# A change to a kernel

A Trainium2 kernel in raw Bass. Each change is traced through the code before it is run; then its result is given, and at the end why.

## The inputs

From the reference program:

~~~python
D_MODEL = 2048
BATCH = 1
SEQ = 256
DEPTH = 1
DEC_BATCH = 8
DEC_SEQ = 8
PAST_LEN = 2048
PAGE_SIZE = 128
MIX_WIDTH = D_MODEL // 2
RWKV_HEAD_DIM = 64
RWKV_HEADS = MIX_WIDTH // RWKV_HEAD_DIM
DECAY_RANK = 64
AAA_RANK = 64
GATE_RANK = 128
SGU_CHUNK = 128
SGU_GROUPS = 8
SGU_GROUP_DIM = MIX_WIDTH // SGU_GROUPS
XATTN_HEADS = 4
XATTN_HEAD_DIM = MIX_WIDTH // XATTN_HEADS
MEM_LEN = 256
N_BRANCH = 3
D_FF = 11 * D_MODEL // 4
CONV_WIDTH = 3
RMS_EPS = 1e-6
LN_EPS = 1e-5
GN_EPS = 64e-5
N_SHIFT = 3 * MIX_WIDTH + DECAY_RANK + AAA_RANK + GATE_RANK
N_IN = N_SHIFT + 2 * MIX_WIDTH + MIX_WIDTH + N_BRANCH * D_MODEL
kernel_name = 'rwkv7_sgu_memxattn_gated_hybrid_step'
_drawn_inputs = setup_inputs
def setup_inputs(seed: int = 0) -> dict:
    key = jax.random.key(seed)
    ks = iter(jax.random.split(key, 48))
    f32 = jnp.float32
    L, D, W, F2 = DEPTH, D_MODEL, MIX_WIDTH, 2 * D_FF
    nrm = lambda shape, s: jax.random.normal(next(ks), shape, f32) * s
    gain = lambda shape: 1.0 + nrm(shape, 0.05)
    return {
        'x_prompt': nrm((BATCH, SEQ, D), 1.0),
        'x_sample': nrm((DEC_BATCH, DEC_SEQ, D), 1.0),
        'mem_prompt': nrm((BATCH, MEM_LEN, D), 1.0),
        'state_wkv': nrm((L, DEC_BATCH, RWKV_HEADS, RWKV_HEAD_DIM, RWKV_HEAD_DIM), 0.3),
        'state_shift': nrm((L, DEC_BATCH, N_SHIFT), 1.0),
        'cache_mem_k': nrm((L, DEC_BATCH, MEM_LEN, XATTN_HEADS, XATTN_HEAD_DIM), 1.0),
        'cache_mem_v': nrm((L, DEC_BATCH, MEM_LEN, XATTN_HEADS, XATTN_HEAD_DIM), 1.0),
        'state_ffn_conv': nrm((L, DEC_BATCH, CONV_WIDTH - 1, F2), 1.0),
        'g_pre_mix': gain((L, D)),
        'w_in': nrm((L, D, N_IN), D ** -0.5),
        'mu_shift': jax.random.uniform(next(ks), (L, N_SHIFT), f32),
        'w0': jax.random.uniform(next(ks), (L, W), f32, -5.0, -0.5),
        'w_decay': nrm((L, DECAY_RANK, W), DECAY_RANK ** -0.5),
        'a0': nrm((L, W), 0.5),
        'w_aaa': nrm((L, AAA_RANK, W), AAA_RANK ** -0.5),
        'w_gate': nrm((L, GATE_RANK, W), GATE_RANK ** -0.5),
        'k_k': 0.85 + nrm((L, W), 0.05),
        'k_a': gain((L, W)),
        'r_k': nrm((L, RWKV_HEADS, RWKV_HEAD_DIM), 0.1),
        'lnx_w': gain((L, W)),
        'lnx_b': nrm((L, W), 0.02),
        'sgu_g': gain((L, W)),
        'sgu_b': nrm((L, W), 0.02),
        'w_s': nrm((L, SGU_GROUPS, SGU_CHUNK, SGU_CHUNK), SGU_CHUNK ** -0.5),
        'b_s': 1.0 + nrm((L, SGU_GROUPS, SGU_CHUNK), 0.1),
        'g_mem': gain((L, D)),
        'w_mem_k': nrm((L, D, W), D ** -0.5),
        'w_mem_v': nrm((L, D, W), D ** -0.5),
        'w_branch': nrm((L, N_BRANCH, W, D), W ** -0.5),
        'w_out': nrm((L, D, D), D ** -0.5),
        'g_post_mix': gain((L, D)),
        'g_pre_ffn': gain((L, D)),
        'w_up': nrm((L, D, F2), D ** -0.5),
        'conv_w': nrm((L, CONV_WIDTH, F2), CONV_WIDTH ** -0.5),
        'conv_b': nrm((L, F2), 0.02),
        'w_down': nrm((L, D_FF, D), D_FF ** -0.5),
        'g_post_ffn': gain((L, D)),
    }
def setup_inputs(seed=0):
    import zlib
    import numpy as np
    out = dict(_drawn_inputs(seed))
    spreads = {}
    factors = {'lnx_b': 6.371, 'sgu_b': 2.835, 'conv_b': 3.433}
    for name, (base, spread) in spreads.items():
        noise = np.random.default_rng([zlib.crc32(name.encode()), seed]).standard_normal(out[name].shape)
        drawn = base * np.exp(spread * noise) if base else spread * noise
        out[name] = __import__('jax').numpy.asarray(drawn.astype(out[name].dtype))
    for name, factor in factors.items():
        out[name] = (out[name] * factor).astype(out[name].dtype)
    return out
~~~

## The kernel

This version passes the check below. Parts that the changes do not touch are left out, as marked.

~~~python
from contextlib import ExitStack, contextmanager
import concourse.bass as bass
from concourse import mybir
F32 = mybir.dt.float32
F32R = mybir.dt.float32r
ALU = mybir.AluOpType
ACT = mybir.ActivationFunctionType
AX_X = mybir.AxisListType.X
ds = bass.ds
P = 128
D = 2048
KD = D // P
TP, NB, TB = 256, 8, 8
TS = NB * TB
T = TP + TS
# ... lines 16 to 21 left out
CH = 64
NCK = TP // CH
NC = NCK + 1
# ... lines 25 to 48 left out
for _name, _n in PARAMS:
    COL[_name] = _at
    _at += _n // P
NPRM = _at
class Prog:
    def __init__(self, eng, sem, own):
        self.eng, self.sem, self.own, self.n, self.k, self.i = eng, sem, own, {}, {}, 0
    def value(self, name):
# ... lines 57 to 59 left out
    def do(self, ins, name=None):
# ... lines 61 to 63 left out
        self.eng.wait_ge(self.sem(name), self.value(name))
    @contextmanager
    def loop(self, start, end, per):
        with self.eng.Fori(start, end) as i:
# ... lines 68 to 76 left out
        for m in per:
            self.n[m] = first[m] + per[m] * (end - start)
def hybrid_step(nc, A, O):
    ctx = ExitStack()
    with ctx:
        sems = {}
        def S(name):
            if name not in sems:
                sems[name] = ctx.enter_context(nc.semaphore(name))
            return sems[name]
# ... lines 87 to 113 left out
        bank = [ctx.enter_context(nc.psum_tensor(f"bank{i}", [P, 512], F32)) for i in range(8)]
# ... lines 115 to 140 left out
        def load_unit(sp, src, c, k=0, i=0):
            if c >= 2 or k:
                count = lin(c - 1, k, i)
                if k:
                    count = sp.to_reg(count)
# ... lines 146 to 195 left out
        def kv(w, k0, n0, nk=8, nn=256):
            return w.rearrange("(kt p) n -> p kt n", p=P)[:, k0:k0 + nk, ds(n0, nn) if not isinstance(n0, int) else slice(n0, n0 + nn)]
# ... lines 198 to 208 left out
        def pool_constants(pool, pp):
# ... lines 210 to 228 left out
            for h in range(2):
                r = slice(64 * h, 64 * h + 64)
# ... lines 231 to 238 left out
                keep(m_st[r, 0:NCK, :], ALU.is_gt, 0, [[0, NCK], [1, 64]], -1)
                keep(m_in[r, :, :], ALU.is_ge, 0, [[0, NC], [1, 64]], -1)
                mv = m_in[r, NCK, :].rearrange("p (b t) -> p b t", b=8)
                keep(mv, ALU.is_ge, 0, [[-8, 8], [0, 8]], 1)
                keep(m_st[r, NCK, :], ALU.is_gt, 0, [[1, 64]], -1)
                mv = m_st[r, NCK, :].rearrange("p (b t) -> p b t", b=8)
# ... lines 245 to 247 left out
            full(m_sc[:, 0:TP].rearrange("p (c t) -> p c t", c=NCK)[:, :, 0:1], 0.0)
# ... lines 249 to 251 left out
        def sp_memory(sp):
            for k in range(2):
                sp.dma_start(mem_tok[k], A["mem_prompt"][128 * k:128 * k + 128, :]).then_inc(S("mem_in"), 16)
        def sp_parameters_and_x(sp):
            row = 0
            for name, n in PARAMS:
                src = A[name].rearrange("(r p) -> r p", p=P)
# ... lines 259 to 265 left out
            shift = A["state_shift"].rearrange("b (j p) -> (b j) p", p=P)
            sp.dma_start(wk[:, 640:768], shift[0:P, :]).then_inc(S("par_in"), 16)
            sp.dma_start(wk[0:80, 768:896], shift[P:208, :]).then_inc(S("par_in"), 16)
            for k in range(2):
                sp.dma_start(x_tok[k], A["x_prompt"][128 * k:128 * k + 128, :]).then_inc(S("x_in"), 16)
            sp.dma_start(x_tok[2], A["x_sample"]).then_inc(S("x_in"), 16)
# ... lines 272 to 294 left out
        def entry_dve(dve, vv):
            vv.do(dve.memset(ss, 1.0), "rs_zero")
            dve.wait_ge(S("sum_mem"), 1)
            vv.do(dve.tensor_scalar(ss[:, 0:2], ss[:, 0:2], 1.0 / D, RMS_EPS, ALU.mult, ALU.add), "ms_ready")
            dve.wait_ge(S("rms_ready"), 1)
            vv.do(dve.reciprocal(rs[:, 0:2], rs[:, 0:2]))
            for j, tok in enumerate(mem_tok):
                vv.do(dve.tensor_scalar(tok, tok, rs[:, j:j + 1], None, ALU.mult), "tok_normed")
            dve.wait_ge(S("prm_ready"), 1)
            vv.do(dve.tensor_scalar(keep_mu[:, :], prm[:, COL["mu_shift"]:COL["mu_shift"] + KSH], -1.0, 1.0, ALU.mult, ALU.add))
            vv.do(dve.tensor_scalar(half_b[:, :], prm[:, COL["w0"]:COL["w0"] + 2 * KW + 1], 0.5, None, ALU.mult))
            dve.wait_ge(S("consts"), 1)
            vv.do(dve.tensor_tensor(m_id[:, :], ident[:, 0:64], ident[:, 64:128], ALU.add))
# ... lines 308 to 345 left out
        def mem_pe(pe):
            pe.wait_ge(S("mem_lo"), 8)
            for u in range(16):
# ... lines 349 to 357 left out
                for tt in range(2):
                    t = 2 * g + tt
                    if u % 4 == 0:
                        bank_free(pe, t)
                    for k in range(4):
                        kk, r = 4 * (u % 4) + k, slice(128 * tt, 128 * tt + 128)
# ... lines 364 to 387 left out
        def mem_dve(dve, vv):
# ... lines 389 to 391 left out
            for u in range(16):
                lo_unit(dve, u + 2)
                if u == 3:
                    dve.wait_ge(S("sum_x"), 1)
                    vv.do(dve.tensor_scalar(ss[:, 2:5], ss[:, 2:5], 1.0 / D, RMS_EPS, ALU.mult, ALU.add), "ms_ready")
# ... lines 397 to 407 left out
        def mem_pool(pool):
            for t in range(8):
                pool.wait_ge(S(f"tile_out{t % 4}"), t // 4 + 1)
                g, tt = t // 2, t % 2
                dst = O["mem_k"] if g < 2 else O["mem_v"]
                pool.dma_start(dst[128 * tt:128 * tt + 128, 512 * (g % 2):512 * (g % 2) + 512], mkv_stage[t % 4])\
# ... lines 414 to 430 left out
        ATT_P = [(f"ps{n}", f"pp{n}", f"po{n}") for n in range(8)]
# ... lines 432 to 437 left out
        for n, (ps_, pp_, po_) in enumerate(ATT_P):
# ... lines 439 to 443 left out
        for n in range(8):
            ORDER_RW += ([f"ps{n + 1}"] if n < 7 else []) + [f"pp{n}", f"po{n}"]
        ORDER_RW += ["wz", "wq"]
        AT_STEP, _n = {}, 0
        for name in ORDER_RW:
            _n += STEPS_RW.get(name, 0)
            AT_STEP[name] = _n
        ALL_W = 8 * UNITS_W
        assert AT_STEP["kt0"] >= 66 and _n <= ALL_W, (AT_STEP, ALL_W)
# ... lines 453 to 482 left out
        def beside_dve(dve):
            def unit(n):
                lo_unit(dve, U_W + n + 2)
            def group(g):
                for c in range(2) if g >= 4 else ():
# ... lines 488 to 490 left out
                    dve.scalar_tensor_tensor(out=rw[:, k, 1:TP], in0=bank[b][:, 0:TP - 1], scalar=mu, in1=rw[:, k, 1:TP],
                                             op0=ALU.mult, op1=ALU.add)
                    s8 = rw[:, k, TP:T].rearrange("p (b t) -> p b t", b=NB)
                    p8 = bank[b][:, TP:T].rearrange("p (b t) -> p b t", b=NB)
                    dve.scalar_tensor_tensor(out=s8[:, :, 1:TB], in0=p8[:, :, 0:TB - 1], scalar=mu, in1=s8[:, :, 1:TB],
                                             op0=ALU.mult, op1=ALU.add)
                    dve.scalar_tensor_tensor(out=s8[:, :, 0], in0=p8[:, :, 0], scalar=keep_mu[:, k:k + 1], in1=s8[:, :, 0],
                                             op0=ALU.mult, op1=ALU.add).then_inc(S(f"tile_out{b}"), 1)
            return Beside(2, unit, group)
        wa_in, sg = qr[:, 0:T], qr[:, T:2 * T]
        s0t = qr[:, 896:1408].rearrange("p (b v) -> p b v", b=NB)
        alm = qr[:, 1408:1920].rearrange("p (b t) -> p b t", b=NB)
        st_ = [qr[:, 1920 + 64 * c:1984 + 64 * c] for c in range(NCK)]
        zc = wk[:, 0:2 * T]
        zc3 = zc.rearrange("p (c k) -> p c k", c=NC)
        v_, alp, be, ka, rh, t_x, t_ad, t_bd, t_bo, t_rt, t_bk, ka_t, t_ck, bon = [wslot(n) for n in range(2, 16)]
        v_t, t_a2, t_b2, alp_t = v_, t_x, be, t_bo
        step_ = wk[:, 3584:3776]
        sam = wk[:, 8 * T:8 * T + 512].rearrange("p (b v) -> p b v", b=NB)
        vtm = wk[:, 8 * T + 512:8 * T + 1024].rearrange("p (b v) -> p b v", b=NB)
        y_, ym, ysq = t_x, zc[:, 0:T], zc[:, T:2 * T]
        cum, ldx, pt = be, ka, t_bk
        rk = t_bo
        kkv, av = rw[:, 24, 0:T], rw[:, 25, 0:T]
        sq = qr[:, 2316:2636]
        wlr = qr[:, 640:896]
        pend_p, pend_s = qr[:, 2176:2180], qr[:, 2180:2188]
        sp_out = qr[0:64, 2188:2316]
        s_out = zz[0:64, 640:1664]
# ... lines 520 to 527 stand in the diff
        OUT, OUT_A = {}, {}
        for _n in PR:
            if _n in ("vT", "kaT", "s0t", "alT", "tr0", "tr1"):
                OUT_A[_n] = len(OUT_A)
            elif _n not in ("z", "za", "g"):
                OUT[_n] = len(OUT)
        N_OUT, N_OUT_A = len(OUT), len(OUT_A)
        PS0, OUT0, OUT0_A = 3, 2, 1
        def pbank(name):
            return bank[6] if name == "g" else bank[RING[PR[name] % 3]]
        def shift_pool(pool):
            pool.wait_ge(S("shift_stage"), 2)
# ... lines 540 to 542 left out
        def wkv_pool(pool, pp):
            def load_low(j):
                n = slice(128 * j, 128 * j + 128)
                pool.dma_start(wlr[0:64, 0:128], A["w_decay"][:, n]).then_inc(S("pair_in"), 16)
                pool.dma_start(wlr[64:128, 0:128], A["w_aaa"][:, n]).then_inc(S("pair_in"), 16)
            def load_state(j):
                for h in range(2):
                    dst = s0raw.rearrange("v (b h k) -> v b h k", b=NB, h=2)[:, :, h, :]
                    pool.dma_start(dst, A["state_wkv"][:, 2 * j + h].rearrange("b v k -> v b k")).then_inc(S("pair_in"), 16)
            def load_gate(j):
                pool.dma_start(wlr[:, 128:256], A["w_gate"][:, 128 * j:128 * j + 128]).then_inc(S("gate_in"), 16)
# ... lines 554 to 560 left out
            for j in range(KW):
                pool.wait_ge(S("wkv_ps"), PS0 + NPR * j + PR["A"] + 1)
                load_low(min(j + 1, KW - 1))
                pool.wait_ge(S("wkv_ps"), PS0 + NPR * j + PR["s0t"] + 1)
# ... lines 565 to 569 left out
                pool.wait_ge(S("ring_out"), OUT0 + N_OUT * j + OUT["trp"] + 1)
# ... lines 571 to 578 left out
                if j == 3:
                    pool.wait_ge(S("parts"), parts_of(U_BR[1] - 1))
                    for n, dst in enumerate((bh, bl)):
                        pool.dma_start(dst[:, :, :].rearrange("p k t -> p (k t)"), A["sgu_parts"][n]).then_inc(S("sgu_back"), 16)
        def row_(tile):
            return rw[:, slice(tile, tile + 1) if isinstance(tile, int) else ds(tile, 1), 0:T].rearrange("p k t -> p (k t)")
        def prepare_kk(dve, vv, j):
            vv.do(dve.tensor_scalar(kkv, row_(j + 8), pcol("k_k", j), None, ALU.mult))
            vv.do(dve.tensor_tensor(sq, kkv, kkv, ALU.mult), "kk_sq")
        def prepare_logs(dve, vv, j):
            dve.wait_ge(S("low_out"), 2 * j + 2)
            vv.do(dve.tensor_scalar(ldx, ldx, -0.5 * C_DECAY, -0.5 * C_DECAY, ALU.mult, ALU.add))
            vv.do(dve.tensor_tensor_scan(cum, m_sc[:, :], ldx, 0.0, ALU.mult, ALU.add))
            vv.do(dve.tensor_tensor(ldx, cum, ldx, ALU.subtract), "logs")
            vv.do(dve.tensor_scalar(av, av, 0.5, 0.5, ALU.mult, ALU.add))
        def prepare_k(dve, vv, j, first=False):
            tmp = t_bd if first else row_(j + 15)
            vv.do(dve.tensor_scalar(tmp, av, -1.0, pcol("k_a", j), ALU.add, ALU.mult))
            vv.do(dve.scalar_tensor_tensor(out=row_(j + 8), in0=tmp, scalar=1.0, in1=row_(j + 8), op0=ALU.add, op1=ALU.mult))
# ... lines 598 to 602 left out
        def prepare_al(dve, vv, j):
            dve.wait_ge(S("exps"), 3 * (j + 1))
            vv.do(dve.scalar_tensor_tensor(out=alp, in0=kkv, scalar=-1.0, in1=ldx, op0=ALU.mult, op1=ALU.mult))
            vv.do(dve.tensor_copy(alm_own, alp[:, TP:T].rearrange("p (b t) -> p b t", b=NB)))
# ... lines 607 to 610 left out
        def prepare_rest(dve, vv, j):
            vv.do(dve.scalar_tensor_tensor(out=rk, in0=row_(j), scalar=pcol("r_k", j), in1=row_(j + 8), op0=ALU.mult,
                                           op1=ALU.mult), "rk_ready")
            vv.do(dve.tensor_copy(pend_p, pt[:, 0:TP].rearrange("p (c t) -> p c t", c=NCK)[:, :, CH - 1]))
            vv.do(dve.tensor_copy(pend_s, pt[:, TP:T].rearrange("p (b t) -> p b t", b=NB)[:, :, TB - 1]))
        alm_own = qr[:, 1408:1408 + 72 * NB].rearrange("p (b t) -> p b t", b=NB)[:, :, 0:TB]
        def wkv_start_dve(dve, vv, beside):
# ... lines 618 to 621 left out
            vv.do(dve.memset(alm, 0.0))
            vv.do(dve.memset(st_[0], 0.0), "ring_out")
# ... lines 624 to 628 left out
            vv.do(dve.tensor_scalar(sq, pbank("ssq")[:, 0:T], 1e-24, None, ALU.max), "ring_out")
            prepare_logs(dve, vv, 0)
            beside.due(AT_STEP["wq"] + 8)
            prepare_k(dve, vv, 0, True)
            beside.due(AT_STEP["wq"] + 12)
            prepare_norm(dve, vv, 0)
            prepare_al(dve, vv, 0)
            beside.due(AT_STEP["wq"] + 20)
            prepare_ops(dve, vv, 0)
            prepare_rest(dve, vv, 0)
            beside.due(10 ** 6)
# ... lines 640 to 646 stand in the diff
        UNIT_END = [next(p for p in range(NPR) if sum(STEPS.get(x, 0) for x in range(p + 1)) >= 8 * (j + 1)) for j in range(6)]
        def wkv_dve(dve, vv, n):
            u = U_BR[n]
            with vv.loop(4 * n, 4 * n + 4, PER_V) as i:
                def weights_low(j):
                    lo_unit(dve, u - 24 * n + j + 2, 6, i)
                def branch(g, c):
                    add_branch(dve, vv, n, g, c, i)
                def ps(name):
                    dve.wait_ge(S("wkv_ps"), PS0 + NPR * i + PR[name] + 1)
                def tt(o, a, b, op, sem=None):
                    vv.do(dve.tensor_tensor(o, a, b, op), sem)
                def masked(o, name, m, sem="ring_out"):
                    ps(name)
                    m = m[:, :, :] if len(m.shape) == 3 else bmid(m[:, :], NC)
                    tt(c5(o), c5(pbank(name)[:, 0:T]), m, ALU.mult, sem)
                def plain(o, name, n=T):
                    ps(name)
                    vv.do(dve.tensor_copy(o[:, 0:n], pbank(name)[:, 0:n]), "ring_out")
                def plus(o, name, n=T):
                    ps(name)
                    tt(o[:, 0:n], o[:, 0:n], pbank(name)[:, 0:n], ALU.add, "ring_out")
                def c3(ap):
                    return ap.rearrange("p (c t) -> p c t", t=CH)
                masked(t_ad, "A", m_ad)
                ps("bonus")
                tt(bon, pbank("bonus")[:, 0:T], row_(i + 16), ALU.mult, "ring_out")
                masked(t_bd, "B", m_bd, None)
                tt(c5(t_bo)[:, 0:NCK], c5(pbank("B")[:, 0:T])[:, 0:NCK], bmid(m_bo[:, :], NCK), ALU.mult, "ring_out")
                ps("beT")
                vv.do(dve.tensor_copy(zc3[:, :, 0:64], c5(pbank("beT")[:, 0:T])), "ring_out")
                ps("Cb")
                tt(zc3[:, :, 64:128], c5(pbank("Cb")[:, 0:T]), m_in[:, :, :], ALU.mult, "ring_out")
                tt(c5(t_rt), c5(t_ad), bmid(m_id[:, :], NC), ALU.add)
                plain(t_a2, "A2")
                plain(t_b2, "B2")
                masked(t_bk, "Bk", m_st)
                weights_low(0)
                plus(t_rt, "RT1")
# ... lines 686 to 691 stand in the diff
                plain(zc, "Z0", 512)
                ps("Z0s")
                vv.do(dve.tensor_copy(zc[:, 512:640], pbank("Z0s")[:, 0:128]), "ring_out")
# ... lines 695 to 702 stand in the diff
                ps("ssq")
# ... lines 704 to 711 stand in the diff
                tt(sam, bmid(t_x[:, TP:T], NB), bc(m_e8[:, :], HD), ALU.mult)
                tt(vtm, bmid(v_t[:, TP:T], NB), bc(m_e8[:, :], HD), ALU.mult, "sam_ready")
                def state(c):
                    ps(f"S{c}")
                    vv.do(dve.tensor_scalar(st_[c], pbank(f"S{c}")[:, 0:64], pend_p[:, c:c + 1], None, ALU.mult), "ring_out")
                state(0)
                prepare_k(dve, vv, i + 1)
                state(1)
                branch(0, 0)
                state(2)
                weights_low(3)
                ps("S4")
                tt(sam, pbank("S4")[:, :].rearrange("p (b v) -> p b v", b=NB), s0t, ALU.add)
                tt(sam, sam, bc(pend_s, HD), ALU.mult, "ring_out")
                state(3)
                branch(0, 1)
                ps("X")
                tt(t_x[:, 64:TP], t_x[:, 64:TP], pbank("X")[:, 0:192], ALU.add, "ring_out")
# ... lines 730 to 736 left out
                ps("g")
                vv.do(dve.scalar_tensor_tensor(out=bon, in0=bon, scalar=pcol("lnx_b", i), in1=bank[6][:, 0:T],
                                               op0=ALU.add, op1=ALU.mult))
                ps("mean")
                vv.do(dve.scalar_tensor_tensor(out=ym, in0=pbank("mean")[:, 0:T], scalar=-1.0 / HD, in1=y_,
                                               op0=ALU.mult, op1=ALU.add), "ring_out")
                tt(ysq, ym, ym, ALU.mult, "ym_sq")
                ps("trp")
                dve.wait_ge(S("state_free"), i + 1)
                vv.do(dve.tensor_copy(sp_out, pbank("trp")[0:64, 0:128]), "ring_out")
                vv.do(dve.scalar_tensor_tensor(out=ym, in0=ym, scalar=pcol("lnx_w", i), in1=bank[6][:, 0:T],
                                               op0=ALU.mult, op1=ALU.mult))
                ps("var")
                vv.do(dve.tensor_scalar(ysq, pbank("var")[:, 0:T], 1.0 / HD, GN_EPS, ALU.mult, ALU.add), "ring_out")
# ... lines 751 to 754 left out
                tt(ym, ym, ysq, ALU.mult)
                tt(row_(i), ym, bon, ALU.add, "gated_out")
# ... lines 757 to 759 left out
        PER_V = {"dve": 23, "kk_sq": 1, "logs": 1, "ring_out": N_OUT, "rk_ready": 1, "ops_ready": 1,
# ... lines 761 to 765 left out
        def prepare_act(act, aa, j, ps=None, beside=None):
            if beside:
                beside.before("wq")
            if ps:
                i = j - 1
                for name, dst, n in (("vT", v_t, T), ("kaT", ka_t, T), ("s0t", qr[:, 896:1408], 512), ("alT", alp_t, 192)):
                    ps(name)
                    aa.do(act.activation(dst[:, 0:n], pbank(name)[:, 0:n], ACT.Copy), "turned_out")
                ps("z")
            else:
                act.wait_ge(S("wkv_ps"), 1)
            aa.do(act.activation(ldx, pbank("z")[:, 0:T], ACT.Tanh, scale=0.5,
                                 bias=half_b[:, ds(j, 1) if ps else slice(0, 1)]), "low_out")
            if ps:
                ps("za")
            else:
                act.wait_ge(S("wkv_ps"), 2)
            aa.do(act.activation(av, pbank("za")[:, 0:T], ACT.Tanh, scale=0.5,
                                 bias=half_b[:, ds(j + 8, 1) if ps else slice(8, 9)]), "low_out")
# ... lines 785 to 790 left out
            if ps:
                act.wait_ge(S("ring_out"), OUT0 + N_OUT * (j - 1) + OUT["ssq"] + 1)
            else:
                act.wait_ge(S("ring_out"), 2)
# ... lines 795 to 797 left out
            if ps:
                ps("mean")
                act.wait_ge(S("ring_out"), OUT0 + N_OUT * j)
                aa.do(act.activation(ysq, ysq, ACT.Sqrt), "gn_sqrt")
                for m in range(2):
                    ps(f"tr{m}")
                    aa.do(act.activation(s_out[:, 512 * m:512 * m + 512], pbank(f"tr{m}")[0:64, :], ACT.Copy), "turned_out")
# ... lines 805 to 808 left out
        def wkv_act(act, aa, n):
            with aa.loop(4 * n, 4 * n + 4, {"low_out": 2, "exps": 3, "kk_root": 1, "v_copied": 1, "gn_sqrt": 1, "turned_out": N_OUT_A}) as i:
# ... lines 811 to 815 left out
                def ps(name):
                    stream(PR[name])
                    act.wait_ge(S("wkv_ps"), PS0 + NPR * i + PR[name] + 1)
                prepare_act(act, aa, i + 1, ps)
# ... lines 820 to 823 left out
        def wkv_start_pe(pe, steps):
            def products(n):
                for _ in range(n):
                    next(steps, None)
            products(STEPS_RW["wz"])
            pe.wait_ge(S("low_ready"), 1)
            pe.wait_ge(S("pair_in"), 64)
            for h, name in enumerate(("z", "za")):
                r = slice(64 * h, 64 * h + 64)
                pe.matmul(pbank(name)[:, 0:T], wlr[r, 0:128], wa_in[r, :], start=True, stop=True).then_inc(S("wkv_ps"), 1)
            products(STEPS_RW["wq"])
            pe.wait_ge(S("kk_sq"), 1)
            pe.matmul(pbank("ssq")[:, 0:T], blk[:, :], sq, start=True, stop=True).then_inc(S("wkv_ps"), 1)
            products(ALL_W)
            pe.wait_ge(S("low_out"), 2)
        def wkv_pe(pe, n):
            u, t = U_BR[n], T_BR[n]
            with pe.Fori(4 * n, 4 * n + 4) as i:
                done = [0]
                def stream():
                    for g in range(2):
                        cu, ct = u - 24 * n + 3 * g, t - 32 * n + 4 * g
                        yield from pe_group_steps(pe, cu, ct, ah, al_, 2, 6, 8, i)
                        if n == 0:
                            pe.wait_ge(S("heads_lo"), 4)
                        else:
                            pe.wait_ge(S("sgu_back"), 32)
                        yield from pe_group_steps(pe, cu + 2, ct + 2, bh, bl, 1, 6, 8, i)
                steps = stream()
                def wait(name, value):
                    value = pe.to_reg(value)
                    pe.wait_ge(S("low_ready"), 1)
                    pe.wait_ge(S(name), value)
                def begin(name, *needs):
                    p = PR[name]
                    assert p == done[0], name
                    for _ in range(STEPS.get(p, 0) - (Y_STEPS if name == "g" else 0)):
                        next(steps, None)
                    if p < 3:
                        wait("ring_out", OUT0 + N_OUT * i)
                        wait("turned_out", OUT0_A + N_OUT_A * i)
                    need = list(needs)
                    if p >= 3 and name != "g":
                        before = list(PR)[p - 3]
                        if before == "g":
                            before = list(PR)[p - 6]
                        if before in ("z", "za"):
                            wait("low_out", 2 * i + 3 + (before == "za"))
                        else:
                            need.append(before)
                    by_dve, by_act = [OUT[m] for m in need if m in OUT], [OUT_A[m] for m in need if m in OUT_A]
                    if by_dve:
                        wait("ring_out", OUT0 + N_OUT * i + 1 + max(by_dve))
                    if by_act:
                        wait("turned_out", OUT0_A + N_OUT_A * i + 1 + max(by_act))
                    return pbank(name)
                def end(ins):
# ... lines 881 to 889 stand in the diff
                def each(name, a, b, needs=(), n=NC):
                    o = begin(name, *needs)
                    for c in range(n):
                        s = slice(64 * c, 64 * c + 64)
                        last = heads(o[:, s], [(a[:, s], b[:, s])])
                    end(last)
                def turned(name, src, chunks=range(NC)):
                    o = begin(name)
                    for n, c in enumerate(chunks):
                        for h in range(2):
                            r = slice(64 * h, 64 * h + 64)
                            last = pe.matmul(o[r, 64 * n:64 * n + 64], src[r, 64 * c:64 * c + 64], m_id[r, :], start=True, stop=True)
                    end(last)
                def zb(c):
# ... lines 904 to 908 left out
                def apply(name, factor, chunks, *needs):
                    o = begin(name, *needs)
                    for n, c in enumerate(chunks):
                        last = heads(o[:, 128 * n:128 * n + 128], [(ch(factor, c), zc[:, 128 * c:128 * c + 128])])
                    end(last)
                o = begin("A")
                wait("ops_ready", i + 1)
                for c in range(NC):
                    s = slice(64 * c, 64 * c + 64)
                    last = heads(o[:, s], [(alp[:, s], be[:, s])])
                end(last)
                o = begin("bonus")
                wait("rk_ready", i + 1)
                end(pe.matmul(o[:, 0:T], blk[:, :], rk, start=True, stop=True))
                each("B", be, alp)
                turned("beT", be)
                each("Cb", be, rh)
                each("A2", t_bd, t_ad, ("Cb",))
                each("B2", t_ad, t_bd)
                each("Bk", ka, alp)
                wait("v_copied", i + 1)
                turned("vT", v_)
                each("RT1", t_b2, t_rt, ("B2",))
                each("B4", t_a2, t_b2)
                each("Ck", ka, rh)
                turned("kaT", ka)
                each("RT2", t_bd, t_rt, ("B4",))
                o = begin("s0t")
# ... lines 937 to 964 stand in the diff
                end(last)
                def state(c):
                    o = begin(f"S{c}", f"S{c - 1}" if c else "G")
                    end(heads(o[:, 0:64], [(zb(c), ch(t_x, c)), (ch(ka_t, c), ch(v_t, c))] + ([(ch(step_, c - 1), st_[c - 1])] if c else [])))
                state(0)
                state(1)
                state(2)
                o = begin("S4")
                wait("sam_ready", i + 1)
                end(heads(o[:, :], [(zb(NCK), sam.rearrange("p b v -> p (b v)")), (ch(ka_t, NCK), vtm.rearrange("p b v -> p (b v)"))]))
                state(3)
                o = begin("X", "S2")
                for c in range(1, NCK):
                    last = heads(ch(o, c - 1), [(ch(alp, c), st_[c - 1])])
                end(last)
                for _ in range(Y_STEPS):
                    next(steps, None)
                wait("ring_out", OUT0 + N_OUT * i + 1 + OUT["X"])
                wait("gated_out", i + 1)
                for c in range(NC):
                    terms = [(ch(t_x, c), zcb(c)), (ch(v_t, c), ch(t_ck, c))]
                    if 0 < c < NCK:
                        terms.append((st_[c - 1], ch(rh, c)))
                    heads(ch(bank[6], c), terms, stop=c < NCK, skip_group_check=c == NCK)
                for b in range(NB):
                    w = slice(TP + 8 * b, TP + 8 * b + 8)
                    last = heads(bank[6][:, w], [(s0t[:, b, :], rh[:, w])], start=False, stop=b == NB - 1, skip_group_check=True)
                last.then_inc(S("y_ps"), 1)
                o = begin("g")
                wait("y_out", i + 1)
                wait("gate_in", 16 * i + 16)
                end(pe.matmul(o[:, 0:T], wlr[:, 128:256], sg, start=True, stop=True))
                o = begin("mean")
                end(pe.matmul(o[:, 0:T], blk[:, :], y_, start=True, stop=True))
                def state_turned(m):
                    o = begin(f"tr{m}", "S4")
                    for b in range(4):
                        last = pe.transpose(o[0:64, 128 * b:128 * b + 128], sam[:, 4 * m + b, :], ident[:, :])
                    end(last)
                o = begin("trp", "S3")
                end(pe.transpose(o[0:64, 0:128], st_[3], ident[:, :]))
                o = begin("var")
                wait("ym_sq", i + 1)
                end(pe.matmul(o[:, 0:T], blk[:, :], ysq, start=True, stop=True))
# ... lines 1009 to 1013 left out
        def guv_pe(pe):
            def loop(a, b):
                with pe.Fori(a, b) as i:
# ... lines 1017 to 1022 left out
        def guv_act(act, aa):
# ... lines 1024 to 1031 left out
            with act.Fori(0, 2) as i:
                for g in range(2):
                    group(4, g, gv, 0, i)
            with act.Fori(2, 3) as i:
# ... lines 1036 to 1039 left out
            with act.Fori(3, 4) as i:
                for g in range(2):
                    group(4, g, gu, -8, i)
        def guv_dve(dve, vv):
            vv.do(dve.memset(q[:, :, T:XT_], 0.0), "q_pad")
            with dve.Fori(0, 2) as i:
# ... lines 1046 to 1049 left out
            vv.do(dve.tensor_reduce(v_mu, gv.rearrange("p k t -> p t k"), AX_X, ALU.add), "v_sum")
# ... lines 1051 to 1054 left out
            vv.do(dve.tensor_tensor(gv, gv, bmid(v_mu, KW), ALU.add), "v_centred")
            for u in range(U_GUQ + 12, U_GUQ + 16):
                if u == U_GUQ + 14:
                    dve.wait_ge(S("v_squares"), 1)
                    vv.do(dve.tensor_reduce(v_rs, sq_v.rearrange("p (k t) -> p t k", k=KW), AX_X, ALU.add), "v_sum")
# ... lines 1060 to 1067 left out
        def sgu_pool(pool):
            pool.wait_ge(S("xn_lo"), 4)
            pool.dma_start(ws_raw, A["w_s"].rearrange("g t s -> t g s")).then_inc(S("ws_in"), 16)
            pool.wait_ge(S("vt_out"), 6)
            pool.dma_start(O["sgu_v"], vtok[0:TS, 2, :]).then_inc(S("sguv_stored"), 16)
        def sgu_dve(dve, vv, beside):
# ... lines 1074 to 1077 left out
            vv.do(dve.tensor_scalar(v_rs, bank[5][:, 0:T], 1.0 / W, LN_EPS, ALU.mult, ALU.add), "v_var")
# ... lines 1079 to 1087 left out
            for k in range(KW):
                vv.do(dve.tensor_scalar(gv[:, k, :], gv[:, k, :], pcol("sgu_g", k), pcol("sgu_b", k), ALU.mult, ALU.add), "v_normed")
# ... lines 1090 to 1101 left out
        def sgu_act(act, aa, beside):
            b_s = A["b_s"].rearrange("(o g) t -> o g t", o=1)
# ... lines 1104 to 1123 left out
        def sgu_pe(pe, steps):
            def end(ins):
                ins.then_inc(S("sgu_ps"), 1)
# ... lines 1127 to 1131 left out
            end(pe.matmul(bank[5][:, 0:T], ones[:, :], v_rs, start=True, stop=True))
            pe.wait_ge(S("ws_in"), 16)
            for n in range(2):
                for k in range(4):
                    last = pe.transpose(bank[6 + n][:, 128 * k:128 * k + 128], ws_raw[:, 4 * n + k, :], ident[:, :])
                end(last)
            products("rep")
            pe.wait_ge(S("ws_out"), 2)
            end(pe.matmul(bank[4][0:TS, 0:64], rep8, ws_t[0:8, :, 0:8], start=True, stop=True))
            for f in range(6):
# ... lines 1142 to 1150 left out
                end(last)
# ... lines 1152 to 1154 left out
            for g in range(8):
# ... lines 1156 to 1160 left out
                o, c = bank[4 + g % 4], slice(128 * g, 128 * g + 128)
# ... lines 1162 to 1164 left out
                end(pe.matmul(o[:, TP:T], vtok[0:TS, 2, c], ws_s[:, g, :], start=False, stop=True, skip_group_check=True))
# ... lines 1166 to 1177 left out
        def attn_pool(pool):
            def load(b, dst, cache, mem, sem):
                src = A[cache][b].rearrange("(m p) h d -> p m (h d)", p=P) if b < NB else O[mem].rearrange("(m p) c -> p m c", p=P)
# ... lines 1181 to 1194 left out
            for n, src in enumerate((bh, bl)):
                pool.dma_start(A["sgu_parts"][n], src[:, :, :].rearrange("p k t -> p (k t)")).then_inc(S("sgu_away"), 16)
# ... lines 1197 to 1212 left out
        def attn_dve(dve, vv, beside):
# ... lines 1214 to 1239 left out
            for n in range(8):
# ... lines 1241 to 1254 left out
                if n == 5:
                    dve.wait_ge(S("sig_g"), 3)
                    vv.do(dve.tensor_scalar(sg, sg, 0.5, 0.5, ALU.mult, ALU.add), "low_ready")
# ... lines 1258 to 1288 left out
        def attn_pe(pe, steps):
            def end(ins):
                ins.then_inc(S("at_ps"), 1)
# ... lines 1292 to 1294 left out
            def keys(b, f):
# ... lines 1296 to 1306 left out
                end(last)
            def turn_p(n, nv):
# ... lines 1309 to 1312 left out
                end(last)
# ... lines 1314 to 1319 left out
            for b in range(NB):
# ... lines 1321 to 1330 left out
                end(last)
# ... lines 1332 to 1348 left out
                end(last)
# ... lines 1350 to 1353 left out
                end(last)
            kt = kts_[NB % 2]
            def scores(n):
                h, t = n // 2, n % 2
                products(f"ps{n}")
# ... lines 1359 to 1366 left out
                end(last)
            scores(0)
            for n in range(8):
# ... lines 1370 to 1381 left out
                end(last)
# ... lines 1383 to 1405 left out
        def add_branch(dve, vv, n, g, c, i):
# ... lines 1407 to 1411 left out
            dve.scalar_tensor_tensor(out=gate, in0=gate, scalar=1.0, in1=bank[tb % 4][:, 0:T],
                                     op0=ALU.add, op1=ALU.mult).then_inc(S(f"tile_out{tb % 4}"), 1)
            dve.wait_ge(S(f"tile_out{tb % 4}"), 2 * i + tb // 4 + 1)
            m = mix[:, ds(4 * i - 16 * n + 2 * g + c, 1), :].rearrange("p k t -> p (k t)")
            vv.do(dve.tensor_tensor(m, m, gate, ALU.add), "gate_free")
        def branch_pe(pe):
            with pe.Fori(8, 12) as i:
# ... lines 1419 to 1422 left out
        def branch_act(act, aa):
# ... lines 1424 to 1426 left out
            with act.Fori(8, 12) as i:
# ... lines 1428 to 1443 left out
        def add_squares_dve(dve, n, k=0, i=0):
            dve.wait_ge(S("tile_squares"), lin(n + 1, k, i))
            dve.wait_ge(S("squares_added"), lin(n + (4 if n >= KD else 2), k, i))
            dve.tensor_tensor(red, red, gs[:, n % 2, :], ALU.add).then_inc(S("squares_added"), 1)
# ... lines 1448 to 1451 left out
        def out_pe(pe):
            with pe.Fori(0, 4) as i:
                for g in range(2):
                    pe_group(pe, U_OUT + 2 * g, T_OUT + 2 * g, ah, al_, 2, 4, 4, i, None if g else "mx_lo")
        def out_act(act, aa):
# ... lines 1457 to 1460 left out
            with act.Fori(0, 4) as i:
# ... lines 1462 to 1470 left out
        def out_dve(dve, vv):
# ... lines 1472 to 1478 left out
            with dve.Fori(0, 4) as i:
# ... lines 1480 to 1493 left out
        def rms_dve(dve, vv, n, sq):
            for c in range(4):
                dve.wait_ge(S("rms_squares"), c + 1)
                vv.do(dve.tensor_reduce(red_more if c else red, sq[:, 1280 * c:1280 * c + 1280].rearrange("p (k t) -> p t k", k=4),
                                        AX_X, ALU.add), None)
                if c:
                    vv.do(dve.tensor_tensor(red, red, red_more, ALU.add), "rms_sum" if c == 3 else None)
            rms_root_dve(dve, vv, n)
        def rms_root_dve(dve, vv, n):
            dve.wait_ge(S("rms_ps"), n + 1)
            vv.do(dve.tensor_scalar(rstd, bank[4][:, 0:T], 1.0 / D, RMS_EPS, ALU.mult, ALU.add), "rms_mean")
# ... lines 1505 to 1516 left out
        def res_pool(pool, pp):
            pool.wait_ge(S("bl_ready"), 2)
            for k in range(2):
                pool.dma_start(x2_tok[k], A["x_prompt"][128 * k:128 * k + 128, :]).then_inc(S("x2_in"), 16)
            pool.dma_start(x2_tok[2], A["x_sample"]).then_inc(S("x2_in"), 16)
            pool.dma_start(cst_raw.rearrange("p (j n) -> p j n", n=P),
                           A["state_ffn_conv"].rearrange("b r (k c) -> (b r k) c", c=P).rearrange("(j p) c -> p j c", p=P))\
# ... lines 1524 to 1543 left out
        def res_dve(dve, vv):
            dve.wait_ge(S("squares_added"), KD + 2)
            rms_root_dve(dve, vv, 0)
            for k in range(KD):
# ... lines 1548 to 1550 left out
                vv.do(dve.tensor_tensor(mix[:, k, :], mo[:, k, :], bank[4 + k % 4][:, 0:T], ALU.add), "h_ready")
# ... lines 1552 to 1589 left out
        def down_pe(pe, u, t, k=0, i=0, c=0):
            pe.wait_ge(S("ff_lo"), lin(c, 2 if k else 0, i))
            for g in range(4):
                pe.wait_ge(S("lo_done"), lin(u + g + 1, 12 if k else 0, i))
                s = (u + g) % NS
                for c4 in range(4):
                    tt = t + 4 * g + c4
                    bank_free(pe, tt, 24 if k else 0, i)
                    for kk in range(4):
                        o = 512 * kk + 128 * c4
                        last = three(pe, bank[tt % 4][:, 0:T], hi[s][:, o:o + P], lo[s][:, o:o + P],
                                     bh[:, kk, :], bl[:, kk, :], kk == 0, kk == 3)
                    last.then_inc(S("parts"), 1)
        def ffn_pe(pe):
            up_pe(pe, UF, TF, 0, 0, "hn_lo")
            up_pe(pe, UF + 4, TF + 4)
            with pe.Fori(0, NCH - 1) as i:
# ... lines 1607 to 1610 left out
        def ffn_act(act, aa):
# ... lines 1612 to 1624 left out
            def gate():
                act.wait_ge(S("gate_conv"), aa.value("gate_act") + 1)
# ... lines 1627 to 1660 left out
        def ffn_dve(dve, vv):
            def conv(t, q, k=0, i=0):
# ... lines 1663 to 1666 left out
                def col(c):
                    return ds(4 * i + c, 1) if k else slice(c, c + 1)
                vv.do(dve.tensor_copy(smp_c(ext)[:, l, :, 0:2],
                                      cst.rearrange("p (b r) k -> p b r k", r=2)[:, :, :, col(tile)].rearrange("p b r k -> p b (r k)")))
                for j in range(3):
                    w = prm[:, col(COL["conv_w"] + 88 * j + tile)]
                    o, x = dst[:, l, 0:336], ext[:, l, j:j + 336]
                    if j == 0:
                        vv.do(dve.tensor_scalar(o, x, w, prm[:, col(COL["conv_b"] + tile)], ALU.mult, ALU.add))
                    else:
                        vv.do(dve.scalar_tensor_tensor(out=o, in0=x, scalar=w, in1=o, op0=ALU.mult, op1=ALU.add),
# ... lines 1678 to 1681 left out
            def value(turn):
# ... lines 1683 to 1691 left out
            def down(u, t, g, k=0, i=0):
                for c in range(4):
                    tt = t + 4 * g + c
                    b = tt % 4
                    dve.wait_ge(S("parts"), lin(parts_of(u + g) - 3 + c, 32 if k else 0, i))
                    f = facc[:, 4 * g + c, :]
                    dve.tensor_tensor(f, f, bank[b][:, 0:T], ALU.add).then_inc(S(f"tile_out{b}"), 1)
                    dve.wait_ge(S(f"tile_out{b}"), lin(tt // 4 + 1, 6 if k else 0, i))
# ... lines 1700 to 1707 left out
            with vv.loop(0, NCH - 1, PER_F) as i:
# ... lines 1709 to 1712 left out
                value(i)
# ... lines 1714 to 1731 left out
            value(NCH - 1)
# ... lines 1733 to 1758 left out
        def end_dve(dve, vv):
            dve.wait_ge(S("squares_added"), 2 * KD + 4)
            rms_root_dve(dve, vv, 2)
            for k in range(KD):
                vv.do(dve.scalar_tensor_tensor(out=facc[:, k, :], in0=facc[:, k, :], scalar=pcol("g_post_ffn", k), in1=rstd,
                                               op0=ALU.mult, op1=ALU.mult), "y_scaled" if k % 2 else None)
                if k % 2 == 0:
                    vv.do(dve.tensor_tensor(facc[:, k, :], facc[:, k, :], mix[:, k, :], ALU.add), "y_ready")
        def end_pe(pe):
# ... lines 1768 to 1772 left out
            for n, (at, m) in enumerate(pieces):
# ... lines 1774 to 1788 left out
        def end_pool(pool, pp):
            for k in range(1, KD, 2):
                pool.wait_ge(S("y_scaled"), (k + 1) // 2)
                pp.do(pool.tensor_tensor(facc[:, k, :], facc[:, k, :], mix[:, k, :], ALU.add), "y_ready_odd")
# ... lines 1793 to 1819 left out
        def _(sp):
            sp_memory(sp)
            for u in range(16):
# ... lines 1823 to 1825 left out
                load_unit(sp, kv(A["w_mem_k"] if g < 2 else A["w_mem_v"], 4 * (u % 4), 512 * (g % 2), 4, 512), u)
            for n, at in enumerate((NSH + W, NSH)):
                with sp.Fori(2 * n, 2 * n + 2) as i:
                    for g in range(2):
                        for h in range(2):
                            load_unit(sp, kv(A["w_in"], 8 * h, 512 * i + at - 1024 * n + 256 * g), U_GUQ + 2 * g + h, 4, i)
            for n in range(UNITS_W // 2):
                at = NSH + 2 * W + 256 * n if n < 4 else 256 * RW_ORDER[n - 4]
                for h in range(2):
                    load_unit(sp, kv(A["w_in"], 8 * h, at), U_W + 2 * n + h)
# ... lines 1836 to 1934 left out
def kernel(**inputs):
# ... lines 1936 to 1941 left out
    for name, shape in _INS.items():
        a = _np.ascontiguousarray(_np.asarray(inputs[name])).reshape(shape)
        arrays[f"in_{name}"] = a
        ins[name] = nc.dram_tensor(f"in_{name}", a.shape, _mybir.dt.from_np(a.dtype), kind="ExternalInput").ap()
    for name, shape, _ in _OUTS:
        outs[name] = nc.dram_tensor(f"out_{name}", shape, _mybir.dt.float32, kind="ExternalOutput").ap()
    ins["sgu_parts"] = nc.dram_tensor("sgu_parts", (2, P, KW * T), F32R, kind="Internal").ap()
# ... lines 1949 to 1951 left out
~~~

## The check

Each version is built for the chip and then run in the instruction-level simulator with its race detector on. The run must end, and the outputs must be finite and agree with the reference within bounds. A version can fail by a data race, a semaphore race, a deadlock, NaN or inf, wrong values, a read of memory that it has not written, or a refusal by the build. The simulator fills memory that was never written with NaN and refuses most reads of bytes that still belong to an earlier tile. The race detector takes semaphore waits and drains, with what follows from them, as order. Queue order serves between TensorE's matmuls and transposes, except in the row-tile case below; on another engine it does not order a compute instruction's write after an earlier compute instruction's read, whatever the distance. It also counts as data races, when nothing orders them, two engines on one PSUM bank and 32-partition quadrant, reads included; two matmuls from different row tiles of one tiling mode into one bank and quadrant; and two Pool instructions in which different Q7 cores both read or both write the same 16 partitions, the cores being counted from each operand's start partition. A wait on an engine's compute instruction covers its earlier compute instructions. Most reads of SBUF or PSUM bytes last written under another tensor's name are refused, padding included.

## Change 1, to the kernel above

~~~diff
--- before.py
+++ after.py
@@ -520,8 +520,8 @@
         s0raw = zz[64:128, 640:1664]
         RING = (4, 5, 7)
         PR = {}
-        for _n in ["A", "bonus", "B", "beT", "Cb", "A2", "B2", "Bk", "vT", "RT1", "B4", "Ck", "kaT", "RT2", "s0t",
-                   "Q", "QT", "Z0", "Z0s", "Q2", "QT2", "XB", "Z1", "QT4", "alT", "Z2", "z", "za", "ssq", "Z3", "X4", "G",
+        for _n in ["A", "bonus", "B", "beT", "Cb", "A2", "B2", "Bk", "vT", "RT1", "B4", "Ck", "kaT", "RT2", "s0t", "XB",
+                   "Q", "QT", "Z0", "Z0s", "alT", "Q2", "QT2", "Z1", "X4", "QT4", "z", "za", "Z2", "ssq", "Z3", "G",
                    "S0", "S1", "S2", "S4", "S3", "X", "g", "mean", "trp", "var", "tr0", "tr1"]:
             PR[_n] = len(PR)
         NPR = len(PR)
@@ -640,7 +640,8 @@
             for t in range(4):
                 dve.wait_ge(S(f"tile_out{t}"), 14 if t >= 2 else 15)
             dve.wait_ge(S("mix_zero"), 1)
-        STEPS = {"A": 8, "RT1": 4, "RT2": 4, "Q": 3, "XB": 4, "Z2": 4, "Z3": 4, "S0": 4, "S2": 4, "X": 3, "g": 5, "mean": 1}
+        STEPS = {"A": 8, "A2": 3, "Q": 2, "Q2": 2, "QT4": 2, "Z2": 2, "Z3": 4, "G": 4, "S1": 3, "S2": 3, "S3": 3, "X": 3,
+                 "g": 7, "mean": 1, "var": 1}
         Y_STEPS = 4
         STEPS = {PR[_n]: v for _n, v in STEPS.items()}
         assert sum(STEPS.values()) == 48, sum(STEPS.values())
@@ -686,6 +687,7 @@
                 plain(t_bd, "B4")
                 masked(t_ck, "Ck", m_in)
                 plus(t_rt, "RT2")
+                plain(t_x, "XB")
                 prepare_kk(dve, vv, i + 1)
                 plain(t_a2, "Q", TP)
                 plain(t_b2, "QT", TP)
@@ -695,8 +697,9 @@
                 weights_low(1)
                 plain(t_ad, "Q2", TP)
                 plain(t_bd, "QT2", TP)
-                plain(t_x, "XB")
                 plus(zc, "Z1", 512)
+                ps("X4")
+                tt(t_x[:, TP:T], t_x[:, TP:T], pbank("X4")[:, 0:64], ALU.add, "ring_out")
                 plain(t_rt, "QT4", TP)
                 plus(zc, "Z2", 512)
                 weights_low(2)
@@ -704,8 +707,6 @@
                 vv.do(dve.tensor_scalar(sq, pbank("ssq")[:, 0:T], 1e-24, None, ALU.max), "ring_out")
                 plus(zc, "Z3", 512)
                 prepare_logs(dve, vv, i + 1)
-                ps("X4")
-                tt(t_x[:, TP:T], t_x[:, TP:T], pbank("X4")[:, 0:64], ALU.add, "ring_out")
                 ps("G")
                 tt(c3(step_), c3(pbank("G")[:, 0:192]), bmid(m_id[:, :], NCK - 1), ALU.add, "ring_out")
                 dve.wait_ge(S("turned_out"), OUT0_A + N_OUT_A * i + OUT_A["s0t"] + 1)
@@ -881,9 +882,9 @@
                     ins.then_inc(S("wkv_ps"), 1)
                     done[0] += 1
                 def heads(out, pairs, start=True, stop=True, **kw):
-                    for h in range(2):
-                        r = slice(64 * h, 64 * h + 64)
-                        for n, (a, b) in enumerate(pairs):
+                    for n, (a, b) in enumerate(pairs):
+                        for h in range(2):
+                            r = slice(64 * h, 64 * h + 64)
                             last = pe.matmul(out[r, :], a[r, :], b[r, :], start=start and n == 0,
                                              stop=stop and n == len(pairs) - 1, **kw)
                     return last
@@ -937,28 +938,28 @@
                 for b in range(NB):
                     last = pe.transpose(o[:, 64 * b:64 * b + 64], s0raw[:, 128 * b:128 * b + 128], ident[64:128, 64:128])
                 end(last)
+                each("XB", t_bk, v_t)
                 each("Q", t_rt, t_bo, ("RT2",), NCK)
                 each("QT", t_bo, t_rt, (), NCK)
                 apply("Z0", t_rt, range(NCK))
                 apply("Z0s", t_rt, range(NCK, NC))
+                turned("alT", alp, range(1, NCK))
                 each("Q2", t_b2, t_a2, ("QT",), NCK)
                 each("QT2", t_a2, t_b2, (), NCK)
-                each("XB", t_bk, v_t)
                 apply("Z1", t_b2, range(NCK), "Z0s")
+                o = begin("X4", "s0t")
+                end(heads(o[:, 0:64], [(alm[:, b, :], s0t[:, b, :]) for b in range(NB)]))
                 each("QT4", t_ad, t_bd, ("QT2",), NCK)
-                turned("alT", alp, range(1, NCK))
-                apply("Z2", t_bd, range(NCK), "Z1")
                 o = begin("z")
                 wait("pair_in", 64 * i + 128)
                 end(pe.matmul(o[:, 0:T], wlr[0:64, 0:128], wa_in[0:64, :], start=True, stop=True))
                 o = begin("za")
                 end(pe.matmul(o[:, 0:T], wlr[64:128, 0:128], wa_in[64:128, :], start=True, stop=True))
+                apply("Z2", t_bd, range(NCK), "Z1")
                 o = begin("ssq")
                 wait("kk_sq", i + 2)
                 end(pe.matmul(o[:, 0:T], blk[:, :], sq, start=True, stop=True))
                 apply("Z3", t_rt, range(NCK), "Z2")
-                o = begin("X4", "s0t")
-                end(heads(o[:, 0:64], [(alm[:, b, :], s0t[:, b, :]) for b in range(NB)]))
                 o = begin("G", "Z3")
                 for c in range(1, NCK):
                     last = heads(ch(o, c - 1), [(ch(alp_t, c - 1), zb(c))])
~~~

### Trace

1. Hunks in order.
- `PR` is reordered: XB moves to 15, alT to 20, X4 to 24, Z2 to 28 and ssq to 29. This remaps banks 4/5/7 and the `ring_out`/`wkv_ps` counts.
- `STEPS` has new placements for the branch products. `Y_STEPS` stays 4.
- DVE copies XB into `t_x` right after RT2, before `prepare_kk` and Q. The old copy, after QT2, is removed.
- DVE adds X4 into `t_x[:, TP:T]` after Z1, no longer after `prepare_logs`.
- `heads` swaps its loops, so half-heads now alternate inside each term.
- PE issues XB, alT, X4 and Z2 in the new order.

2. Names and counts. New indices are A0 … RT2 13, s0t 14, XB 15, Q 16, QT 17, Z0 18, Z0s 19, alT 20, Q2 21, QT2 22, Z1 23, X4 24, QT4 25, z 26, za 27, Z2 28, ssq 29, Z3 30, G 31, S0 32. NPR stays 44. PE's order matches, so `assert p == done[0]` holds. DVE's copies follow the new `OUT` order: RT2, XB, Q, QT, Z0, Z0s, Q2, QT2, Z1, X4, QT4, Z2, ssq, Z3, G. ACT keeps vT, kaT, s0t, alT, which matches `OUT_A`, then z, za.

3. `STEPS` sum: 8+3+2+2+2+2+4+4+3+3+3+3+7+1+1 = 48, so the assert passes. For g, 7−4 = 3 steps are taken in `begin` and 4 before Y.

4. `heads`: can alternating halves break accumulation or collide? Half 0 writes `out[0:64]` (quadrants 0, 1) and half 1 writes `out[64:128]` (quadrants 2, 3). The Trainium skill's PSUM page states that a first matmul clears bits only over the bank times the quadrants it writes, and that different quadrants of one bank may be accessed together. So half 1's start leaves half 0's partial sum alone, and row tiles 0 and 64 never share a quadrant. Each half keeps its term order. The last matmul is still half 1 of the last term.

5. Ring reuse inside the loop. XB (15) waits for Ck's copy (12 is kaT, handled through `turned_out`). Q (16) waits on RT2. Z1 (23) waits on alT, by ACT. X4 (24) waits on Q2 and s0t. QT4 (25) waits on QT2. za (27) waits on X4. Z2 (28) waits on QT4, which follows Z1. ssq (29) takes bank 7 after z: `before in ("z", "za")` gives `low_out` 2i+3. Z3 (30) takes bank 4 after za and waits for 2i+4. Correction on XB: its predecessor at index 12 is kaT, so Ck (11) is s0t's predecessor. The loop's bank reuse holds.

6. Startup reuse. `pbank("ssq")` was index 28, bank 5. It is now 29%3 = 2, bank 7, which z (26%3 = 2) also uses. In `wkv_start_pe` z goes to bank 7, ACT reads it for `low_out`, and PE then issues ssq into bank 7 after `products(STEPS_RW["wq"])` and `kk_sq` ≥ 1. The explicit `low_out` ≥ 2 comes only afterwards. Does something order ACT's read before ssq's write? It could only come from waits inside the products, or from DVE's waits before `prepare_kk` (lines 618 to 621). Those lines are left out, so a possible race stays open here without being shown.

7. Progress. DVE calls `weights_low(1)` after Z0s. Unit 1 (steps 9 to 16) now ends inside `begin("QT4")` (running sums: A 8, A2 11, Q 13, Q2 15, QT4 17), where it used to end at RT2. PE reaches QT4 only after X4's wait on DVE's Q2 copy, which follows `weights_low(1)`. If `lo_unit` needed unit 1 finished, this would be a cycle. With three or more slots it needs only unit 0, finished at A. `NS` and `lo_unit` are left out, so nothing is concluded.
For `weights_low(2)`, unit 2 ends at step 24 in `begin("G")`, whose steps run before its waits. For `weights_low(3)`, unit 3 ends at step 32 in `begin("S2")`.

8. alT moved earlier. ACT writes `alp_t[:, 0:192]`, and `alp_t` is `t_bo`. Readers of `t_bo` are Q and QT (16, 17), both before alT (20) on PE. ACT's wait on `wkv_ps` for alT covers them. G, the reader of `alp_t`, comes later, and Z1's wait on alT already orders it. No reader of the old `t_bo` remains.

9. XB moved earlier: is `t_x` free, and does it stay intact until S0? The names are bound by `v_t, t_a2, t_b2, alp_t = v_, t_x, be, t_bo`, so `t_a2` is the same slot as `t_x`.
- Write order hazard first: B4 (10) is the last reader of the old `t_a2`. XB's `wkv_ps` wait covers it.
- DVE then runs, in order, `plain(t_x, "XB")`, writing columns 0:320, and `plain(t_a2, "Q", TP)`, writing columns 0:256 of the same slot.
- Before the change the order was Q into `t_a2`, then Q2 and QT2 reading it, then XB into `t_x`. XB replaced a dead Q.
- Now Q replaces a live XB. Nothing re-copies XB, since the old copy is deleted.

10. Consequence in trip i = 0. Columns 256:320 keep XB, and X4 adds to them correctly. Columns 0:256 hold Q. `state(0)` on PE uses `(zb(0), ch(t_x, 0))`, so the first state receives Q's chunk in place of XB's. S1, S2 and S3 do likewise. X is then added onto Q in `t_x[:, 64:TP]`, and Y multiplies `ch(t_x, c)` by `zcb(c)` for prompt chunks 0 to 3. The same happens in a middle trip, i = 5, and at i = 11 or whichever is last; correction: with `Fori(4 * n, 4 * n + 4)` and one trip per pair of heads, KW = 8, so the last trip is i = 7. Every trip is affected.

11. Is the overwrite visible as another kind of fault? Both copies are ordered by `vv.do` waits on DVE. Q2 and QT2 read the intended Q, and S0 reads bytes written under the same slot. It is neither an unordered access nor an unwritten read. Q is a finite product of masked matrices, so the results should stay finite while prompt outputs and final states differ from the reference by far more than rounding.

12. X4's new place: `tt(t_x[:, TP:T], …)` touches 256:320 only. Q's copy stops at 256, so decode columns survive. `alm` is read by X4 earlier than before; ACT's s0t copy is covered by the need `"s0t"`.

13. Weighing. The overwrite of XB by Q is certain on every schedule and ends as wrong finite values. The startup reuse of bank 7 by z and ssq would be met earlier, as a race, if the unprinted lines give no order. The slot question at `weights_low(1)` would be a hang only with two slots. The printed lines prove only the overwrite, so the forecast is wrong values, with the bank 7 race as the main alternative.

Verdict before the run: it gives wrong values (chance of passing: 3 in 100).

### Result

The version failed with a data race.

~~~text
PsumBankConflict: PSUM bank conflict (core 0): PE WRITE(bank7) and the earlier Activation READ(bank7) both use PSUM bank 7, partitions 0-31, and nothing orders them: the earlier instruction is Activation instruction #233 and engine PE is only synchronized with Activation instructions through #232.
Prior Instruction I-1773 : ACT Activation wait:S[wkv_ps]>=1 out=[dt.float32@work_set+1600:[[5120, 128], [1, 320]]] in=[dt.float32@bank7_set:[[512, 128], [1, 320]], dt.float32@half_bias_set:[[17, 128], [1, 1]], 0.5, 0] func=ActivationFunctionType.Tanh  update:S[low_out]++1
Current Instruction I-9158 :  PE Matmult wait:S[kk_sq]>=1 out=[dt.float32@bank7_set:[[512, 128], [1, 320]]] in=[dt.float32@q_set+2316:[[2752, 128], [1, 320]], dt.float32@head_ones_set:[[128, 128], [1, 128]]] start_tensor_calc=True stop_tensor_calc=True tile_size=(128, 128) tile_position=(0, 0)  update:S[wkv_ps]++1
~~~

## Trying a fix

Step 6 found it: at start-up PE's `ssq` (29 % 3) writes bank 7 while Activation instruction #233, the `z` Tanh, reads it, and `kk_sq` orders neither. PE needs `low_out` ≥ 1 there. Step 9's overwrite is mended through `t_bk`, dead after XB; step 7's likely two-slot stall through `STEPS`.

~~~diff
--- before.py
+++ after.py
@@ -641,6 +641,6 @@
                 dve.wait_ge(S(f"tile_out{t}"), 14 if t >= 2 else 15)
             dve.wait_ge(S("mix_zero"), 1)
-        STEPS = {"A": 8, "A2": 3, "Q": 2, "Q2": 2, "QT4": 2, "Z2": 2, "Z3": 4, "G": 4, "S1": 3, "S2": 3, "S3": 3, "X": 3,
-                 "g": 7, "mean": 1, "var": 1}
+        STEPS = {"A": 8, "A2": 3, "Q": 5, "Q2": 4, "QT4": 4, "Z3": 2, "G": 1, "S1": 3, "S2": 3, "S3": 3, "X": 3,
+                 "g": 7, "mean": 2}
         Y_STEPS = 4
         STEPS = {PR[_n]: v for _n, v in STEPS.items()}
@@ -690,5 +690,5 @@
                 plain(t_x, "XB")
                 prepare_kk(dve, vv, i + 1)
-                plain(t_a2, "Q", TP)
+                plain(t_bk, "Q", TP)
                 plain(t_b2, "QT", TP)
                 plain(zc, "Z0", 512)
@@ -835,4 +835,5 @@
             products(STEPS_RW["wq"])
             pe.wait_ge(S("kk_sq"), 1)
+            pe.wait_ge(S("low_out"), 1)
             pe.matmul(pbank("ssq")[:, 0:T], blk[:, :], sq, start=True, stop=True).then_inc(S("wkv_ps"), 1)
             products(ALL_W)
@@ -945,6 +946,6 @@
                 apply("Z0s", t_rt, range(NCK, NC))
                 turned("alT", alp, range(1, NCK))
-                each("Q2", t_b2, t_a2, ("QT",), NCK)
-                each("QT2", t_a2, t_b2, (), NCK)
+                each("Q2", t_b2, t_bk, ("QT",), NCK)
+                each("QT2", t_bk, t_b2, (), NCK)
                 apply("Z1", t_b2, range(NCK), "Z0s")
                 o = begin("X4", "s0t")
~~~

The new wait puts the bank 7 read before `ssq`, and ACT's Tanh needs nothing from it. XB now survives in `t_x`; Q sits in `t_bk` until QT2, before `pt` is written. The steps still sum to 48, with unit 1 ending at Q, unit 2 at QT4 and unit 5 at `mean`, so DVE's splits should not wait on PE work behind them. The main risk is an order of waits in left-out ACT or DVE lines. Chance of passing: 80 in 100.

The patched version passed the check.

The pass confirms the wait before `ssq` and shows no fault from keeping Q in `t_bk`; the patched version was not run on a chip. It cures the race and the overwrite, and keeps the new order. It gives up part of the `STEPS` spread: Z2 and `var` lose their steps. "likely two-slot stall" guesses at left-out lines, as does the write of `pt` after QT2; no run tested the `STEPS` edit alone.

## Why change 1 failed

The deciding rule is in the check and on the Trainium skill's PSUM page: two engines on one bank and quadrant need an order. Before the change `ssq` had index 28 and bank 5, while `z` and `za` used banks 7 and 4, so the startup code needed no wait there. On a chip an overlap raises `PSUM_COLLISION`, and a late ACT would read ssq in place of z. The products between them make an overlap less likely but do not order it.

The trace in hindsight. Step 6 found the exact pair, then left it "open here without being shown", and step 13 ranked it below the XB overwrite. It gave weight to a possible unseen wait. The printed code leaned the other way: `prepare_kk` has no wait, and DVE's wait on `low_out` sits in `prepare_logs`, after the ssq copy. Step 5 had also shown that the loop protects this same reuse through `low_out`, which startup lacked.

Steps 9 and 10 hold by the code, but the first run stopped before that second fault could show. The patched version removes it by giving Q another slot, so XB keeps its early place. Step 7's question about slots stays open: the patched version ends unit 1 at Q, before `weights_low(1)`, so its pass does not tell whether the old placement would have hung.

To carry over. When a reordered list picks PSUM banks by index modulo the ring, recompute the bank of every name also used in the startup code, and find there what orders each write after the bank's previous reader: a wait like the one the loop's generic rule adds, or an order that follows from other waits.
